# Two transformer blocks with RWKV, sparse attention, cross attention and feed-forward

A Trainium2 kernel in Tile, and a series of changes to it. Each change is traced through the code, then its result is given.

`Gen` emits the whole network, much of it as generators, and `weave` interleaves those generators in code order by accumulated cost. Weights stream in through `wsplit`, which splits each block into high and low F32R parts, so that `gemm_g` forms every product from three TensorE matmuls into one PSUM tile. ScalarE and VectorE evacuate PSUM into SBUF tiles, and intermediate results pass between phases through DRAM scratch tensors. Each SBUF tile that `f` makes takes a slot of its tag from an open pool, each PSUM tile takes a bank from `g.banks`, and the framework's dependency tracking orders the accesses. In phase `pa2` the sparse attention stream runs beside `right()`, which traces the RWKV chains and then the `branch` product that reads their output.

## The inputs

The reference program's inputs, by name, type and shape:

~~~text
x: float32 [1, 512, 1024]
norm_mix: float32 [1, 1024]
w_in: float32 [1, 1024, 2048]
w_pool: float32 [1, 4, 128, 128]
pool_scale: float32 [1, 512]
w_out: float32 [1, 1024, 1024]
norm_mlp: float32 [1, 1024]
w_up: float32 [1, 1024, 4096]
w_down: float32 [1, 4096, 1024]
norm_final: float32 [1024]
mem_2: float32 [1, 256, 1024]
rel_bias_2: float32 [32, 16]
norm_mix_2: float32 [1, 1024]
w_in_2: float32 [1, 1024, 8016]
rwkv_mu_2: float32 [1, 3360]
rwkv_w0_2: float32 [1, 1024]
rwkv_w2_2: float32 [1, 64, 1024]
rwkv_a0_2: float32 [1, 1024]
rwkv_a2_2: float32 [1, 64, 1024]
rwkv_g2_2: float32 [1, 160, 1024]
rwkv_kk_2: float32 [1, 1024]
rwkv_ka_2: float32 [1, 1024]
rwkv_rk_2: float32 [1, 16, 64]
rwkv_lnx_w_2: float32 [1, 1024]
rwkv_lnx_b_2: float32 [1, 1024]
nsa_q_gain_2: float32 [1, 64]
nsa_k_gain_2: float32 [1, 3, 64]
cmp_pe_k_2: float32 [1, 32, 64]
cmp_pe_v_2: float32 [1, 32, 64]
cmp_w1_k_2: float32 [1, 2048, 256]
cmp_w2_k_2: float32 [1, 256, 64]
cmp_w1_v_2: float32 [1, 2048, 256]
cmp_w2_v_2: float32 [1, 256, 64]
w_branch_rwkv_2: float32 [1, 1024, 1024]
w_branch_nsa_2: float32 [1, 1024, 1024]
w_mix_out_2: float32 [1, 1024, 1024]
norm_cross_2: float32 [1, 1024]
norm_mem_2: float32 [1, 1024]
ca_wq_2: float32 [1, 1024, 1024]
ca_wkv_2: float32 [1, 1024, 2048]
ca_q_gain_2: float32 [1, 256]
ca_k_gain_2: float32 [1, 256]
ca_wo_2: float32 [1, 1024, 1024]
norm_ffn_2: float32 [1, 1024]
ffn_up_2: float32 [1, 1024, 5632]
ffn_conv_2: float32 [1, 3, 2816]
ffn_conv_b_2: float32 [1, 2816]
ffn_down_2: float32 [1, 2816, 1024]
~~~

## The kernel

This version passes the check below. Parts that the changes do not touch are left out, as marked.

~~~python
from contextlib import ExitStack, contextmanager
import numpy as np
import concourse.bass as bass
import concourse.tile as tile
from concourse import mybir
F32 = mybir.dt.float32
F32R = mybir.dt.float32r
I32 = mybir.dt.int32
AF = mybir.ActivationFunctionType
OP = mybir.AluOpType
AX = mybir.AxisListType
PSUM = bass.MemoryType.PSUM
T = 512
D = 1024
EPS = 1e-6
BIG = 1e30
EM = float(np.exp(-0.5))
def vec_layout():
    cols, n = {}, 0
    for name, k in [("norm_mix", 8), ("norm_mlp", 8), ("norm_final", 8), ("pool_scale", 4),
                    ("norm_mix_2", 8), ("mu", 27), ("w0", 8), ("a0", 8), ("kk", 8), ("ka", 8),
                    ("rk", 8), ("lnx_w", 8), ("lnx_b", 8), ("q_gain", 1), ("k_gain", 3),
# ... lines 23 to 27 left out
VC, NV = vec_layout()
class Gen:
    def __init__(self, tc, A, out, ctx):
        self.tc, self.nc, self.A, self.out, self.ctx = tc, tc.nc, A, out, ctx
        self.n = 0
        self.sx = ""
        self.turn, self.bd, self.pools, self.right = {}, {}, [], []
    def pool(self, name, bufs, **k):
        return self.ctx.enter_context(self.tc.tile_pool(name=name, bufs=bufs, **k))
    def f(self, tag="f", dt=F32, shape=(128, T)):
        self.n += 1
        for t in (tag + self.sx, tag, "f" + self.sx, "f"):
            for pool, bufs in self.pools[::-1]:
                if t in bufs:
                    return pool.tile(list(shape), dt, name=f"{tag}_{self.n}", tag=t, bufs=bufs[t])
    def weave(self, *streams):
        live = [[0.0, i, n, g, c] for i, (n, g, c) in enumerate(streams)]
        while live:
            for s in sorted(live, key=lambda s: s[:2]):
                self.sx = s[2]
                try:
                    w = next(s[3])
                except StopIteration:
                    live.remove(s)
                    break
                if w is not None:
                    s[0] += w / s[4]
                    break
        self.sx = ""
    def run(self, gen):
        for _ in gen:
            pass
    def open_r(self, **bufs):
        c = self.tc.tile_pool(name=f"r{self.n}", bufs=1, side="right", reuse_waits="tile")
        p = c.__enter__()
        self.pools.insert(0, (p, bufs))
        self.right.append(c)
        return p
    def close_r(self):
        self.right.pop().__exit__(None, None, None)
        del self.pools[0]
    def open_x(self, **bufs):
        self.xp = self.open_r(**bufs)
        return [self.xtile(k, F32) for k in range(8)]
    def xtile(self, k, dt):
        self.n += 1
        return self.xp.tile([128, T], dt, name=f"x{k}_{self.n}", tag=f"x{k}", bufs=1)
    def reserve(self, **widths):
        for t, w in widths.items():
            self.f(t, shape=(128, w))
    def const(self, name, shape, dt=F32):
        return self.pools[-1][0].tile(list(shape), dt, name=name, tag=name, bufs=1)
    def ps(self, tag):
        self.n += 1
        tag = tag + self.sx if tag + self.sx in self.banks else tag
        tags = self.banks[tag]
        self.turn[tag] = self.turn.get(tag, -1) + 1
        t = tags[self.turn[tag] % len(tags)]
        return self.pp.tile([128, 512], F32, name=f"ps{tag}_{self.n}", tag=t, bufs=1)
    def vec(self, name, i=0):
        c = VC[name] + i
        return self.vt[:, c:c + 1]
    @contextmanager
    def phase(self, name, **bufs):
        with self.tc.tile_pool(name=name, bufs=1, reuse_waits="tile") as p:
            self.pools.append((p, bufs))
            yield
            self.pools.pop()
    def setup(self):
# ... lines 97 to 102 left out
        self.vt = self.cp.tile([128, NV], F32, name="vt")
        self.zer = self.cp.tile([1, 128], F32R, name="zer")
        self.nc.vector.memset(self.zer.bitcast(F32), 0.0)
        self.ident = self.cp.tile([128, 128], F32, name="ident")
        self.ones = self.cp.tile([128, 128], F32, name="ones")
        self.blk = self.cp.tile([128, 2, 64], F32, name="blk")
# ... lines 109 to 111 left out
    def rsqrt(self, dst, x, n):
# ... lines 113 to 119 left out
        for _ in range(3):
            v.tensor_tensor(t, dst, dst, OP.mult)
            v.tensor_tensor(t, t, h, OP.mult)
            v.scalar_tensor_tensor(dst, t, 1.5, dst, OP.add, OP.mult)
    def split(self, src, tag="act", scale=None):
        nc = self.nc
        h, l = self.f(tag, F32R), self.f(tag, F32R)
        if scale is None:
            nc.scalar.copy(h, src)
            nc.vector.tensor_tensor(l, src, h.bitcast(F32), OP.subtract)
        else:
            nc.scalar.activation(h, src, AF.Copy, scale=scale)
            nc.vector.scalar_tensor_tensor(l, src, scale, h.bitcast(F32), OP.mult, OP.subtract)
        return h, l
# ... lines 134 to 158 left out
    def bcast(self, col, n=T, tag="f"):
        nc = self.nc
        p = self.ps("n")
        for i in range(n // 128):
            nc.tensor.transpose(p[:, i * 128:(i + 1) * 128], col[:, i:i + 1].to_broadcast([128, 128]), self.ident)
        r = self.f(tag)
        nc.scalar.copy(r[:, :n], p[:, :n])
        return r
    def wload(self, src, n):
        ws = self.f("ws", shape=(128, 1024))
        self.nc.sync.dma_start(ws[:, :n], src)
        return ws
    def wsplit(self, src, n, ws=None):
        nc = self.nc
        if ws is None:
            ws = self.wload(src, n)
        wh, wl = self.f("wh", F32R, (128, 1024)), self.f("wl", F32R, (128, 1024))
        nc.scalar.copy(wh[:, :n], ws[:, :n])
        nc.vector.tensor_tensor(wl[:, :n], ws[:, :n], wh[:, :n].bitcast(F32), OP.subtract)
        return wh, wl
    def gemm(self, *a, **k):
        self.run(self.gemm_g(*a, **k))
    def gemm_g(self, W, tiles, acts, evac, k0=0, n=T):
        nc = self.nc
        K = len(acts)
        for t in tiles:
            p = self.ps("g")
            for c in range(0, K, 8):
                kc = min(8, K - c)
                wh, wl = self.wsplit(W[t][:, (k0 + c) * 128:(k0 + c + kc) * 128], kc * 128)
                for k in range(kc):
                    h, l = acts[c + k]
                    s = slice(k * 128, k * 128 + 128)
                    last = c + k == K - 1
                    nc.tensor.matmul(p[:, :n], wh[:, s], h[:, :n], start=c + k == 0, stop=False)
                    nc.tensor.matmul(p[:, :n], wh[:, s], l[:, :n], start=False, stop=False)
                    nc.tensor.matmul(p[:, :n], wl[:, s], h[:, :n], start=False, stop=last)
            evac(t, p)
            yield K * 3 * n / 2400
    def gemm_tok(self, *a, **k):
        self.run(self.gemm_tok_g(*a, **k))
    def gemm_tok_g(self, W, acts, evac, toks=4, ws=None):
        nc = self.nc
        K = len(acts)
        ps = []
        for _ in range(0, toks, 2):
            p = self.ps("g")
            nc.tensor.matmul(p, self.zer, self.zer[:, :1].to_broadcast([1, 512]), start=True, stop=False)
            ps += [p[:, :256], p[:, 256:]]
        for c in range(0, K, 4):
            wh, wl = self.wsplit(W[:, 256 * c:256 * c + 1024], 1024, None if c else ws)
            for k in range(4):
                h, l = acts[c + k]
                ws = slice(256 * k, 256 * k + 256)
                for t in range(toks):
                    s = slice(t * 128, t * 128 + 128)
                    last = c + k == K - 1 and t % 2 == 1
                    nc.tensor.matmul(ps[t], h[:, s], wh[:, ws], start=False, stop=False)
                    nc.tensor.matmul(ps[t], l[:, s], wh[:, ws], start=False, stop=False)
                    nc.tensor.matmul(ps[t], h[:, s], wl[:, ws], start=False, stop=last)
        for t in range(toks):
            evac(t, ps[t])
        yield K * 3 * toks * 256 / 2400
    def q_stack(self, q, par, scale):
        nc = self.nc
        st = self.f("qst", F32R)
        a = slice(64 * par, 64 * par + 64)
        b = slice(64 - 64 * par, 128 - 64 * par)
        nc.scalar.activation(st[a], q[a], AF.Copy, scale=scale)
        nc.vector.scalar_tensor_tensor(st[b], q[a], scale, st[a].bitcast(F32), OP.mult, OP.subtract)
        return st
    def k_stack(self, k, par):
        t = self.f("ld")
        for b in range(2):
            self.nc.sync.dma_start(t[64 * b:64 * b + 64], k[64 * par:64 * par + 64])
        return self.split(t, tag="kst")
    def attend(self, qst, kst, bias, V, o, first, last, gate=None):
        nc = self.nc
        kh, kl = kst
        st = self.f("sm", shape=(128, 32))
        m, s, r = st[:, 0:4], st[:, 4:8], st[:, 8:12]
        P = []
        for i in range(4):
            w = 128 * (i + 1)
            ps = self.ps("a")
            qt = qst[:, i * 128:i * 128 + 128]
            nc.tensor.matmul(ps[:, :w], qt, kh[:, :w], start=True, stop=False)
            nc.tensor.matmul(ps[:, :w], qt, kl[:, :w], start=False, stop=True)
            pt = self.f("p")
            nc.vector.tensor_tensor_reduce(pt[:, :w], ps[:, :w], bias[:, 512 - w:], 1.0, 3e38, OP.add, OP.min,
                                           m[:, i:i + 1])
            nc.scalar.activation(pt[:, :w], pt[:, :w], AF.Exp, bias=m[:, i:i + 1], scale=-1.0,
                                 accum_out=s[:, i:i + 1])
            P.append(pt)
        nc.vector.reciprocal(r, s)
        if gate is not None:
            nc.vector.tensor_tensor(r, r, gate, OP.mult)
        for i, pt in enumerate(P):
            w = 128 * (i + 1)
            if i == 3:
                nc.scalar.activation(pt[:, :w], pt[:, :w], AF.Copy, scale=r[:, i:i + 1])
            else:
                nc.vector.tensor_scalar(pt[:, :w], pt[:, :w], r[:, i:i + 1], None, op0=OP.mult)
        for j in range(4):
            w = 512 - 128 * j
            ps = self.ps("b")
            for i in range(j, 4):
                nc.tensor.transpose(ps[:, (i - j) * 128:(i - j + 1) * 128], P[i][:, j * 128:j * 128 + 128], self.ident)
            ph, pl = self.f("pt", F32R), self.f("pt", F32R)
            nc.scalar.copy(ph[:, :w], ps[:, :w])
            nc.vector.tensor_tensor(pl[:, :w], ps[:, :w], ph[:, :w].bitcast(F32), OP.subtract)
            nc.tensor.matmul(o[:, j * 128:], V(j), ph[:, :w], start=first and j == 0, stop=False)
            nc.tensor.matmul(o[:, j * 128:], V(j), pl[:, :w], start=False, stop=last and j == 3)
    def o_evac(self, O, o, par):
        nc = self.nc
        a = slice(64 * par, 64 * par + 64)
        b = slice(64 - 64 * par, 128 - 64 * par)
        t = self.f("ot")
        nc.scalar.copy(t[a], o[b])
        nc.vector.tensor_tensor(O[a], o[a], t[a], OP.add)
    def v_evac(self, VT, p, heads, rcol):
        nc = self.nc
        src = p[:, :heads * 64].rearrange("p (h d) -> p h d", d=64)
        dst = VT.rearrange("p (h s d) -> p h s d", s=2, d=64)
        nc.scalar.activation(dst[:, :, 0], src, AF.Copy, scale=rcol)
        nc.vector.scalar_tensor_tensor(dst[:, :, 1], src, rcol, dst[:, :, 0].bitcast(F32), OP.mult, OP.subtract)
    def xsplit(self, x, gain):
        xs = []
        for k in range(8):
            h, l, g = self.f("xh", F32R), self.f("xl", F32R), self.vec(gain, k)
            self.nc.scalar.activation(h, x[k], AF.Copy, scale=g)
            self.nc.vector.scalar_tensor_tensor(l, x[k], g, h.bitcast(F32), OP.mult, OP.subtract)
            xs.append((h, l))
        return xs
    def block1(self):
# ... lines 294 to 296 left out
        for k in range(8):
            nc.sync.dma_start(x[k], A["xT"][k * 128:(k + 1) * 128])
            if k == 0:
                nc.sync.dma_start(self.vt, A["vec"])
                ws = self.wload(A["w_v"][0][:, :1024], 1024)
            if k == 4:
                nc.sync.dma_start(self.ident, A["ident"])
                nc.vector.memset(self.ones, 1.0)
        inv = self.const("invcnt", [128, 64])
        wp = self.const("wp", [128, 4, 128])
        xs = self.xsplit(x, "norm_mix")
        cat = {}
        with self.phase("att", VT=8, qk=6, p=6, pt=6, kst=4, qst=2, bias=2, ld=1):
            self.mixer1(x, xs, cat, inv, wp, ws)
        def evac_res(t, p):
            nc.vector.tensor_tensor(x[t], p, x[t], OP.add)
        self.gemm(A["w_out"], range(8), [cat[k] for k in range(8)], evac_res)
        gf = self.vt[:, VC["norm_final"]:VC["norm_final"] + 8]
        gf2 = self.const("gf2", [128, 8])
        nc.vector.tensor_tensor(gf2, gf, gf, OP.mult)
        def evac_last(t, p):
            evac_res(t, p)
            s = acc[0] if t == 0 else self.f("sq")
            nc.scalar.activation(s, x[t], AF.Square)
            if t == 0:
                nc.vector.tensor_scalar(acc[1], s, gf2[:, 0:1], None, op0=OP.mult)
            else:
                nc.vector.scalar_tensor_tensor(acc[1], s, gf2[:, t:t + 1], acc[1], OP.mult, OP.add)
                nc.vector.tensor_tensor(acc[0], acc[0], s, OP.add)
# ... lines 326 to 332 left out
                def evac_up(t, p):
                    a = self.f("f")
                    nc.scalar.activation(a, p, AF.Relu)
                    nc.vector.tensor_tensor(a, a, rs2, OP.mult)
                    nc.scalar.activation(a, a, AF.Square)
                    hid.append(self.split(a, tag="act" if t % 16 < 8 else "hid"))
# ... lines 339 to 343 left out
            def others():
                yield from self.cross_v()
                yield from self.cross_k([3])
# ... lines 347 to 349 left out
    def mixer1(self, x, xs, cat, inv, wp, ws):
        nc, A = self.nc, self.A
        VT, col = {}, []
        def evac_v(i):
            def ev(t, p):
                if not col:
                    col.append(self.norm_stats(x))
                VT[i, t] = self.f("VT", F32R)
                self.v_evac(VT[i, t], p, 4, col[0][:, t:t + 1])
            return ev
# ... lines 360 to 368 left out
        def evac(t, p):
            q = self.f("qk")
            nc.vector.tensor_tensor(q, p, rs, OP.mult)
            qk[t] = q
        def pairs():
            for pr in range(4):
                while 4 + pr not in qk:
                    yield None
                O = self.f("o")
# ... lines 378 to 409 left out
        def rest():
            yield from self.gemm_g(A["w_qku"], [2, 6, 3, 7], xs, evac)
            yield from self.gemm_g(A["w_qku"], range(8, 12), xs, evac_u)
        self.weave(("", pairs(), 48.0), ("", rest(), 30.0))
    def block2(self, x, acc, xs):
# ... lines 415 to 426 left out
        self.colf = self.cp.tile([128, 4], F32, name="colf")
# ... lines 428 to 445 left out
    def shifted(self, p, mu):
        nc = self.nc
        y = self.f("rkv")
        nc.scalar.activation(y, p, AF.Copy, scale=self.mu1[:, mu:mu + 1])
        nc.vector.scalar_tensor_tensor(y[:, 1:], p[:, :T - 1], self.vec("mu", mu), y[:, 1:], OP.mult, OP.add)
        return y
    def rwkv_consts(self):
# ... lines 453 to 467 left out
        nc.vector.memset(self.lead[:, 0:520:65], 1.0)
    def head_stats(self, sq, scale, eps, floor=None):
        nc = self.nc
        p = self.ps("n")
# ... lines 472 to 486 left out
    def rwkv_low(self, xs):
        nc, V, S = self.nc, self.nc.vector, self.nc.scalar
        st = {n: self.const(n, [128, T], F32R) for n in ("stw", "sta", "g0h", "g0l", "g1s")}
        def evac0(t, p):
            z = self.shifted(p, 24 + t)
            if t == 0:
                S.activation(z[0:64], z[0:64], AF.Tanh)
                S.copy(st["stw"][0:64], z[0:64])
                V.tensor_tensor(st["stw"][64:128], z[0:64], st["stw"][0:64].bitcast(F32), OP.subtract)
                S.copy(st["sta"][64:128], z[64:128])
                V.tensor_tensor(st["sta"][0:64], z[64:128], st["sta"][64:128].bitcast(F32), OP.subtract)
                return
            if t == 2:
                nc.sync.dma_start(self.gtd, z)
            n = 128 if t == 1 else 32
            S.activation(z[:n], z[:n], AF.Tanh, scale=0.5)
            V.tensor_scalar(z[:n], z[:n], 0.5, 0.5, op0=OP.mult, op1=OP.add)
            h = st["g0h"] if t == 1 else st["g1s"]
            l = st["g0l"] if t == 1 else st["g1s"][32:64]
            S.copy(h[:n], z[:n])
            V.tensor_tensor(l[:n], z[:n], h[:n].bitcast(F32), OP.subtract)
            if t == 2:
                S.copy(st["g1s"][64:96], z[:32])
        yield from self.gemm_g(self.A["w_in2"], range(3), xs, evac0)
        self.st = st
    def rwkv_fronts(self, xs):
        for pr in range(8):
            yield from self.rwkv_front(pr, xs, pr % 2, pr // 2)
            if pr % 2:
                self.rwkv_solve(pr // 2)
                yield 1.0
    def rwkv_state(self):
        nc, A = self.nc, self.A
        self.rp = self.pools[-1][0]
        zero = lambda n, w: self.const(n, [128, w])
        self.yr = [zero(f"yr{i}", 1024).rearrange("p (h c t) -> p h c t", h=2, c=8) for i in range(2)]
        self.ne, self.et = (zero(n, 512).rearrange("p (c t) -> p c t", c=4) for n in ("ne", "et"))
        for t in (self.yr[0][:64], self.yr[1][:64], self.ne, self.et):
            nc.gpsimd.memset(t, 0.0)
        self.cen = self.const("cen", [128, 64])
        nc.sync.dma_start(self.cen, A["cen"])
        self.decay = self.const("decay", [128, 8, 2, 8])
    def rwkv_backs(self):
        for h in range(2):
            self.nc.sync.dma_start(self.decay[64:, :, h], self.decd[:, 64 * h:64 * h + 64].rearrange("r k c -> k r c"))
        ops = yield from self.rwkv_operands(0)
        last = iter(())
        for pr in range(8):
            out = {}
            def operands():
                if pr < 7:
                    out["ops"] = yield from self.rwkv_operands(pr + 1)
            live = [self.rwkv_chain(pr, out, *ops), operands(), last]
            while live:
                for g in list(live):
                    try:
                        yield next(g)
                    except StopIteration:
                        live.remove(g)
            last = self.rwkv_finish(pr, *out["y"])
            ops = out.get("ops")
        yield from last
    def rwkv_front(self, pr, xs, j, b):
        nc, A, V, S = self.nc, self.A, self.nc.vector, self.nc.scalar
        z = {}
        def evac(t, p):
            i = (t - 3) // 8
            z[i] = self.shifted(p, i * 8 + pr)
# ... lines 555 to 560 left out
        def lora(n, s):
            p = self.ps("a")
            nc.tensor.matmul(p, wh[:, s:s + 128], st[n], start=True, stop=False)
            nc.tensor.matmul(p, wl[:, s:s + 128], st[n], start=False, stop=True)
            return p
# ... lines 566 to 600 left out
        AR = self.f("ar", shape=(128, 1024)).rearrange("p (e c t) -> p e c t", e=2, t=64)
# ... lines 602 to 604 left out
        KB = self.f("kb", shape=(128, 1024)).rearrange("p (c e t) -> p c e t", c=8, e=2)
# ... lines 606 to 609 left out
        TA, TR = (self.f("lt", shape=(128, 1024)).rearrange("p (h c t) -> p h c t", h=2, c=8) for _ in range(2))
# ... lines 611 to 631 left out
    def rwkv_solve(self, b):
# ... lines 633 to 639 left out
        Y = self.f("ys").rearrange("p (c s) -> p c s", s=32)
        pr = self.f("yp")
        nc.sync.dma_start(Y, self.A["y0"])
        for t in range(1, 32):
# ... lines 644 to 648 left out
        dst = self.ydr[b].rearrange("n (i two) s -> two n i s", two=2)
        for par in range(2):
            nc.gpsimd.dma_start(dst[par], Y[64 * par:64 * par + 64])
    def rwkv_operands(self, pr):
        nc, V, S = self.nc, self.nc.vector, self.nc.scalar
        j, b = pr % 2, pr // 2
        dma = nc.sync.dma_start
        tags = iter(("bk",) * 3 if j else ("ws", "wh", "wl"))
        big = lambda t: self.f(t, shape=(128, 1024)).rearrange("p (h c t) -> p h c t", h=2, c=8)
        fl = lambda a: a.rearrange("p h c t -> p (h c t)")
        KB = self.f("kb", shape=(128, 1024)).rearrange("p (c n) -> p c n", c=8)
        dma(KB.rearrange("p c n -> p (c n)"), self.kbd[pr])
        v = self.f("v")
        dma(v, self.vgd[pr, 0])
        L1, L3, L4 = big(next(tags)), big(next(tags)), big(next(tags))
        VS, VU, YR = big("vs"), big("vu"), self.yr[j]
        Y0, Y1, X0 = (self.f("yc", shape=(128, 128)).rearrange("p (c s) -> p c s", s=32) for _ in range(3))
        src = self.ydr[b].rearrange("(j k n) r s -> j k r n s", j=2, k=2)[j]
        for k in range(2):
            r = slice(32 * k, 32 * k + 32)
            dma(YR[r].rearrange("p h c t -> p (h c) t")[:, :, r], src[k])
        ta = self.tad[pr].rearrange("p (h c t) -> p h c t", h=2, c=8)
        for g in range(4):
            h, c2, r = g // 2, g % 2, slice(32 * g, 32 * g + 32)
            ch = slice(8 * h + c2, 8 * h + 8, 2)
            dma(Y0[r], src[0][:, ch])
            dma(Y1[r], src[1][:, ch])
            dma(self.ne[r, :, r], ta[64:96, h, c2::2, 32:])
        for h in range(2):
            a = slice(64 * h, 64 * h + 64)
            dma(YR[64:, h], self.vgd[pr, 7][a].rearrange("p (c t) -> p c t", c=8))
            dma(L1[64:, h], self.vgd[pr, 6][a].rearrange("p (c t) -> p c t", c=8))
        dma(fl(L1)[:64], self.tad[pr][:64])
        dma(fl(L4), self.trd[pr])
# ... lines 683 to 691 left out
        for h in range(2):
# ... lines 693 to 697 left out
            yield 0.9
        dma(fl(VU)[:64], fl(VS)[:64])
        p = self.ps("a").rearrange("p (c t) -> p c t", c=4)
        for c in range(4):
            nc.tensor.matmul(p[:, c, :32], self.ne[:, c], X0[:, c], start=True, stop=True)
        for g in range(4):
            r = slice(32 * g, 32 * g + 32)
            S.copy(self.et[r, :, r], p[r, :, :32])
        p = self.ps("a").rearrange("p (c t) -> p c t", c=4)
        for c in range(4):
            nc.tensor.matmul(p[:, c, :32], self.et[:, c], Y1[:, c], start=True, stop=True)
        for g in range(4):
            r = slice(32 * g, 32 * g + 32)
            S.copy(YR[:32, g // 2, g % 2::2, 32:], p[r, :, :32])
        yield 2.0
        return L1, L3, L4, VS, VU, YR
    def rwkv_chain(self, pr, out, L1, L3, L4, VS, VU, YR):
        nc, V, S = self.nc, self.nc.vector, self.nc.scalar
        Y = self.f("y", shape=(128, 1024)).rearrange("p (c n) -> p c n", c=8)
        for c in range(8):
            p = self.ps("b").rearrange("p (e h t) -> p e h t", e=4, h=2)[:64]
            n = 128 if c else 64
            for h in range(2):
                nc.tensor.matmul(p[:, 0, h], L1[:n, h, c], VS[:n, h, c], start=True, stop=True)
            rhs = self.f("rh", shape=(128, 128)).rearrange("p (h t) -> p h t", h=2)[:64]
            S.copy(rhs, p[:, 0])
            for h in range(2):
                nc.tensor.matmul(p[:, 1, h], YR[:64, h, c], rhs[:, h], start=True, stop=True)
            V.tensor_copy(VU[64:, :, c], p[:, 1])
            if c < 7:
                for h in range(2):
                    nc.tensor.matmul(p[:, 2, h], L3[:, h, c], VU[:, h, c], start=True, stop=True)
                d = self.decay[64:, pr, :, c:c + 1].to_broadcast([64, 2, 64])
                S2 = VS[64:, :, c + 1]
                if c == 0:
                    V.tensor_tensor(S2, p[:, 2], d, OP.mult)
                else:
                    V.tensor_tensor(S2, p[:, 2], VS[64:, :, c], OP.add)
                    V.tensor_tensor(S2, S2, d, OP.mult)
            if c % 4 == 0:
                yp = self.ps("o").rearrange("p (c h v) -> p c h v", c=4, h=2)[:64]
            for h in range(2):
                y = yp[:, c % 4, h]
                nc.tensor.matmul(y, L4[:, h, c], VU[:, h, c], start=True, stop=c == 0)
                if c:
                    nc.tensor.matmul(y, YR[64:, h, c], VS[64:, h, c], start=False, stop=True)
            if c % 4 == 3:
                S.copy(Y[:64, c - 3:c + 1].rearrange("p c n -> p (c n)"), yp.rearrange("p c h v -> p (c h v)"))
            yield 1.2
        g, bv = self.f("vgb"), self.f("vgb")
        nc.sync.dma_start(g, self.vgd[pr, 1])
        nc.sync.dma_start(bv, self.vgd[pr, 2])
        out["y"] = Y[:64], g, bv
    def rwkv_finish(self, pr, Y, g, bv):
        nc, V, S = self.nc, self.nc.vector, self.nc.scalar
        sq = self.f("y", shape=(128, 1024))[:64]
        S.activation(sq, Y.rearrange("p c n -> p (c n)"), AF.Square)
        st = self.f("sm", shape=(128, 32))[:64]
        ms, col = st[:, 0:16], st[:, 16:32]
        V.tensor_reduce(ms, sq.rearrange("p (g v) -> p g v", v=64), AX.X, OP.add)
        V.tensor_scalar(ms, ms, 1.0 / 64, 64e-5, op0=OP.mult, op1=OP.add)
        self.rsqrt(col, ms, 16)
        Yv = Y.rearrange("p c (h v) -> p (c h) v", h=2)
        V.tensor_tensor(Yv, Yv, col[:, :, None].to_broadcast([64, 16, 64]), OP.mult)
        yield 1.0
        p = self.ps("a")
        for c in range(8):
            nc.tensor.transpose(p[:, 64 * c:64 * c + 64], Y[:, c], self.ident[:64, :64])
        y = self.f("yo")
        S.activation(y, p, AF.Identity, bias=self.vec("lnx_b", pr), scale=self.vec("lnx_w", pr))
        V.tensor_tensor(y, y, bv, OP.add)
        V.tensor_tensor(y, y, g, OP.mult)
        nc.sync.dma_start(self.yrd[pr], y)
        if "y_r" in self.dbg:
            nc.sync.dma_start(self.dbg["y_r"][pr * 128:(pr + 1) * 128], y)
        yield 2.2
    def projections(self, xs):
        nc, A, S = self.nc, self.A, self.nc.scalar
        W = A["w_in2"]
        def plain(t, p):
            z = self.f("f")
            S.copy(z, p)
            nc.gpsimd.dma_start(self.kvd[t - 35], z)
        yield from self.gemm_g(W, range(35, 39), xs, plain)
        yield from self.nsa_compressed()
        def normed(t, p):
            gain = self.vec("q_gain") if t < 35 else self.vec("k_gain", 1 if t < 41 else 2)
            z = self.head_norm(p, gain)
            nc.gpsimd.dma_start(self.qd[t - 27] if t < 35 else self.kvd[t - 35], z)
        yield from self.gemm_g(W, range(39, 43), xs, normed)
        for gp in range(2):
            def evac_v(t, p):
                z = self.f("f")[:, :256]
                S.copy(z, p)
                nc.gpsimd.dma_start(self.vd[gp, t], z)
            yield from self.gemm_tok_g(A["w_vsw"][gp], xs, evac_v)
        yield from self.gemm_g(W, range(27, 35), xs, normed)
    def merge_gates(self, xs, tiles):
        def evac(t, p):
            z = self.f("f")
            self.nc.scalar.activation(z, p, AF.Tanh, scale=0.5)
            self.nc.gpsimd.dma_start(self.zmd[t - 43], z)
        yield from self.gemm_g(self.A["w_in2"], tiles, xs, evac)
    def nsa_consts(self):
# ... lines 802 to 824 left out
        nc.scalar.copy(self.gt, p.rearrange("p (i g) -> p i g", i=4)[:, :, 32:80])
    def compress(self, src, which):
        nc, A, V, S = self.nc, self.A, self.nc.vector, self.nc.scalar
        blk = [self.f("blk", shape=(128, 1024)).rearrange("p (j g n) -> p j g n", j=8, g=4) for _ in range(2)]
# ... lines 829 to 861 left out
    def head_norm(self, p, gain):
# ... lines 863 to 868 left out
        return z
    def nsa(self):
        nc, A, V, S = self.nc, self.A, self.nc.vector, self.nc.scalar
        for gp in range(2):
            yield from self.nsa_groups(gp, *self.cmp)
    def nsa_compressed(self):
        nc, A, V, S = self.nc, self.A, self.nc.vector, self.nc.scalar
        k = lambda n, w: self.rp.tile([128, w], F32R, name=n, tag=n, bufs=1)
        self.cmp = kc2, vc = (k("kch", 128), k("kcl", 128)), k("vc", 512).rearrange("p (g s d) -> p g s d", g=4, s=2)
        self.gt = self.rp.tile([128, 4, 48], F32, name="gt", tag="gt", bufs=1)
# ... lines 879 to 882 left out
        def load(i):
            t = self.f("src")
            nc.sync.dma_start(t, self.kvd[i])
            return t
# ... lines 887 to 914 left out
        yield 1.0
    def norm_col(self, sq):
        nc = self.nc
        n = sq.shape[0]
        p = self.ps("n")
        nc.tensor.matmul(p[:, 0:1], sq, self.ones[:n, :1], start=True, stop=True)
        ms, col = self.f("sm", shape=(128, 32))[:, :1], self.f("col", shape=(128, 8))
        nc.vector.tensor_scalar(ms, p[:, 0:1], 1.0 / n, EPS, op0=OP.mult, op1=OP.add)
        self.rsqrt(col[:, :1], ms, 1)
        return col
    def nsa_groups(self, gp, kc, vc):
        nc, A, V, S = self.nc, self.A, self.nc.vector, self.nc.scalar
        kst = {}
        for br in (1, 2):
            for par in range(2):
                kst[br, par] = self.k_stack(self.kvd[2 + 2 * br + gp], par)
        VT = self.f("vt", F32R, (128, 4 * 4 * 128)).rearrange("p (t k n) -> p t k n", t=4, k=4)
        for t2 in range(2):
            z = self.f("ld").rearrange("p (t k d) -> p t k d", t=2, d=64)
            for t in range(2):
                nc.sync.dma_start(z[:, t].rearrange("p k d -> p (k d)"), self.vd[gp, 2 * t2 + t])
            v = VT[:, 2 * t2:2 * t2 + 2]
            S.copy(v[:, :, :, 0:64], z)
            V.tensor_tensor(v[:, :, :, 64:128], z, v[:, :, :, 0:64].bitcast(F32), OP.subtract)
        for gl in range(2):
            g = 2 * gp + gl
            qst = {}
            for i in range(2):
                q = self.f("ld")
                nc.sync.dma_start(q, self.qd[2 * g + i])
                for par in range(2):
                    qst[2 * i + par] = self.q_stack(q, par, -0.125)
            cb = self.f("ld")
            nc.sync.dma_start(cb, bass.AP(tensor=self.gfd.tensor, offset=self.gfd.offset + 4 * g * 1056 + 513,
                                          ap=[[1056, 4], [-16, 32], [1, 512]]))
            kz = self.f("kz", F32R, (128, 448)).rearrange("p (i n) -> p i n", i=2)
            nc.gpsimd.memset(kz.bitcast(F32), 0.0)
            for i, k in enumerate(kc):
                S.copy(kz[:, i, 96:128], k[:, 32 * g:32 * g + 32].bitcast(F32))
            ps = self.ps("a")
            for h in range(4):
                for i in range(2):
                    nc.tensor.matmul(ps, kz[:, i, 96 - 32 * h:224 - 32 * h], qst[h], start=h + i == 0, stop=h + i == 4)
            V.tensor_tensor(cb, ps, cb, OP.add)
            ps = self.ps("b")
# ... lines 960 to 978 left out
            for i in range(4):
                nc.tensor.transpose(ps[:, i * 128:i * 128 + 128], e[:, i * 128:i * 128 + 128], self.ident)
            pc = self.split(ps, tag="pc")
            yield 6.0
            O = None
            for h in range(4):
                hd = 4 * g + h
                par = h % 2
                if par == 0:
                    O = self.f("o")
                bias = self.f("bias")
                nc.sync.dma_start(bias, bass.AP(tensor=self.grd.tensor, offset=self.grd.offset + hd * 128 * 640 + 127,
                                                ap=[[639, 128], [1, 512]]))
                o = self.ps("o")
                hs = slice(32 * h, 32 * h + 32)
                for i in range(2):
                    nc.tensor.matmul(o, vc[hs, g].rearrange("p s d -> p (s d)"), pc[i][hs], start=i == 0, stop=False)
                for br in (1, 2):
                    kv = 2 * (br - 1) + gl
                    self.attend(qst[h], kst[br, gl], bias, lambda j: VT[:, j, kv], o,
                                False, br == 2, gate=self.gt[:, :, 3 * hd + br])
                    yield 3.6
                self.o_evac(O, o, par)
                if par == 1:
                    pr = hd // 2
                    nc.sync.dma_start(self.ynd[pr], O)
                    if "y_n" in self.dbg:
                        nc.sync.dma_start(self.dbg["y_n"][pr * 128:(pr + 1) * 128], O)
    def branch(self, W, src, gates, dst, tags=("act",) * 8, f="f", gb="gb"):
        nc, V = self.nc, self.nc.vector
        y = []
        for k in range(8):
            t = self.f(f)
            nc.sync.dma_start(t, src[k])
            if tags[k] == "act":
                y.append(self.split(t))
            else:
                hl = self.f(tags[k], F32R, (128, 1024))
                h, l = hl[:, :512], hl[:, 512:]
                nc.scalar.copy(h, t)
                V.tensor_tensor(l, t, h.bitcast(F32), OP.subtract)
                y.append((h, l))
        def evac(n, p):
            g = self.f(gb)
            nc.sync.dma_start(g, self.zmd[gates + n])
            V.scalar_tensor_tensor(g, g, 1.0, p, OP.add, OP.mult)
            dst(n, g)
        yield from self.gemm_g(W, range(8), y, evac)
    def mix(self):
        nc, A, V = self.nc, self.A, self.nc.vector
        mg = []
        def merge(n, g):
            t = self.f("gb")
            nc.sync.dma_start(t, self.brd[n])
            V.tensor_tensor(g, g, t, OP.add)
            mg.append(self.split(g, tag="act", scale=0.5))
        self.run(self.branch(A["w_br_n"], self.ynd, 8, merge))
        x = self.open_x()
        for k in range(8):
            nc.sync.dma_start(x[k], self.x2d[k])
        rs = self.bcast(self.colf)
        for k in range(8):
            V.scalar_tensor_tensor(x[k], x[k], self.vec("norm_final", k), rs, OP.mult, OP.mult)
            if "first" in self.dbg:
                nc.sync.dma_start(self.dbg["first"][k * 128:(k + 1) * 128], x[k])
        def evac_res(t, p):
            V.tensor_tensor(x[t], p, x[t], OP.add)
            if "h1" in self.dbg:
                nc.sync.dma_start(self.dbg["h1"][t * 128:(t + 1) * 128], x[t])
        self.gemm(A["w_mix"], range(8), mg, evac_res)
        self.x = x
# ... lines 1050 to 1073 left out
            def evac(t, p):
                a = self.f("cz")[:, :256]
                V.tensor_tensor(a, p[:, :256], rs[:, :256], OP.mult)
                z.append(a)
# ... lines 1078 to 1087 left out
            def evac_v(t, p):
                a = self.f("cz")[:, :256]
                S.activation(a, p, AF.Copy, scale=col[:, t:t + 1])
                nc.sync.dma_start(self.cvd[t, h // 2, :, 256 * (h % 2):256 * (h % 2) + 256], a)
            yield from self.gemm_tok_g(A["w_cav"][h], ms, evac_v, toks=2)
    def cross(self):
        nc, A, V, S = self.nc, self.A, self.nc.vector, self.nc.scalar
        x = self.x
        K, VX = [], {}
# ... lines 1097 to 1110 left out
        for h in range(4):
            z = []
            def evac(t, p):
                a = self.f("f")
                V.tensor_tensor(a, p, rs, OP.mult)
                z.append(a)
# ... lines 1117 to 1124 left out
            P = []
# ... lines 1126 to 1151 left out
        def evac_res(t, p):
            V.tensor_tensor(x[t], p, x[t], OP.add)
            if "h2" in self.dbg:
                nc.sync.dma_start(self.dbg["h2"][t * 128:(t + 1) * 128], x[t])
# ... lines 1156 to 1174 left out
            def evac_b(t, p):
                V.tensor_tensor(hid[n], hid[n], p, OP.mult)
                hid[n] = self.split(hid[n], scale=0.5)
            self.gemm(A["w_fup"], [22 + n], xs, evac_b)
        def evac_out(t, p):
            y = self.f("f")
            V.tensor_tensor(y, p, x[t], OP.add)
            nc.sync.dma_start(self.out[t * 128:(t + 1) * 128], y)
        self.gemm(A["w_fdn"], range(8), hid, evac_out)
def emit(tc, A, out, dbg={}):
    nc = tc.nc
    with ExitStack() as ctx:
        g = Gen(tc, A, out, ctx)
        g.dbg = dbg
        scr = lambda n, s: setattr(g, n, nc.dram_tensor(n, s, F32, kind="Internal").ap())
        for n, s in dict(x2d=(8, 128, T), yrd=(8, 128, T), ynd=(8, 128, T), gtd=(128, T), gfd=(16, 1056),
                         grd=(16, 128, 640), adr=(4, 2, 4, 8, 32, 32), ydr=(4, 64, 32, 32), decd=(8, 128, 8), kbd=(8, 128, 1024), trd=(8, 128, 1024), tad=(8, 128, 1024), vgd=(8, 8, 128, T),
                         kvd=(8, 128, T), qd=(8, 128, T), vd=(2, 4, 128, 256), zmd=(16, 128, T), brd=(8, 128, T),
                         ckd=(8, 128, 256), cvd=(2, 2, 128, T)).items():
            scr(n, s)
        g.setup()
        with g.phase("b1", act=16, f=3, sq=4, rs=3):
            xs = g.block1()
        g.banks = {"g": "01", "g_p": "23", "a": "45", "n": "6", "n_p": "7", "b": "67"}
        g.close_r()
        with g.phase("rec"):
            g.rwkv_state()
            with g.phase("pa1", f=7, src_p=2, blk=2, cw=2, lt=3, kb=1, rkv=6, ar=1, cum=2, cx=1, ys=1, yp=1, f_p=4, cx_p=1, ws_p=2, wh_p=2, wl_p=2, **{"as": 1}):
                g.rwkv_consts()
                g.reserve(rkv=512, f=512, cum=520, cx=512, ar=1024, kb=1024, lt=1024, ys=512, yp=512, src_p=512, blk=1024,
                          cw=1024, cx_p=512, f_p=512, ws_p=1024, wh_p=1024, wl_p=1024, **{"as": 1024})
                g.run(g.rwkv_low(xs))
                def others():
                    yield from g.projections(xs)
                    yield from g.merge_gates(xs, range(43, 59))
                g.weave(("", g.rwkv_fronts(xs), 240.0), ("_p", others(), 200.0))
            g.close_r()
            g.banks = {"a": "01", "b": "23", "n": "2", "o": "4", "a_b": "5", "b_b": "6", "o_b": "7", "g_b": "56"}
            with g.phase("pa2", f=4, ld=3, qst=6, kst=8, p=8, pt=4, bias=2, pc=2, kz=2, o=2, ot=1, vt=1,
                         kb=2, v=2, bk=3, vs=2, vu=2, yc=6, vgb=4, y=3, yo=1, rh=2):
                g.reserve(kb=1024, v=512, vs=1024, vu=1024, yc=128, rh=128, ld=512, kst=512, vt=2048, qst=512, f=512, pc=512, bias=512)
                def put(n, y):
                    nc.sync.dma_start(g.brd[n], y)
                def right():
                    yield from g.rwkv_backs()
                    yield from g.branch(A["w_br_r"], g.yrd, 0, put, "kb kb vs vu bk bk bk y".split(), "vgb", "vgb")
                g.weave(("", g.nsa(), 190.0), ("_b", right(), 240.0))
        g.banks = {"g": "01", "n": "2", "a": "34", "b": "56", "o": "7"}
        with g.phase("tail", act=60, f=16, gb=3):
            g.mix()
            g.cross()
            g.ffn()
        g.close_r()
def packw(W):
    K, N = W.shape
    return np.ascontiguousarray(W.reshape(K // 128, 128, N // 128, 128).transpose(2, 1, 0, 3)).reshape(N // 128, 128, K)
def tokw(W):
    K, N = W.shape
    return np.ascontiguousarray(W.reshape(K // 128, 128, N).transpose(1, 0, 2)).reshape(128, K // 128 * N)
def bucket_table(dist):
    first = list(range(17)) + [19, 21, 24, 27, 31, 35, 40, 46, 52, 59, 67, 77, 87, 99, 113]
    b = np.searchsorted(first, np.maximum(dist, 0), side="right") - 1
    oh = (b[None, :] == np.arange(32)[:, None]) & (dist >= 0)[None]
    return oh.astype(np.float32), np.tile(np.where(dist < 0, BIG, 0.0).astype(np.float32), (16, 1))
def constants():
# ... lines 1240 to 1252 left out
    c["cen"] = (np.tile(np.eye(64), (2, 1)) - 1.0 / 64).astype(np.float32)
# ... lines 1254 to 1261 left out
def layout(inp):
# ... lines 1263 to 1272 left out
    vec = np.zeros((128, NV), np.float32)
    def put(name, arr):
        arr = np.asarray(arr).reshape(-1, 128)
        vec[:, VC[name]:VC[name] + arr.shape[0]] = arr.T
# ... lines 1277 to 1304 left out
    put("q_gain", np.tile(g["nsa_q_gain_2"][0], 2))
    put("k_gain", np.tile(g["nsa_k_gain_2"][0][:, None], (1, 2, 1)))
# ... lines 1307 to 1330 left out
def kernel(**inputs):
# ... lines 1332 to 1335 left out
    A = {k: nc.dram_tensor("in_" + k, v.shape, F32, kind="ExternalInput").ap() for k, v in arrays.items()}
    out = nc.dram_tensor("out_0", (D, T), F32, kind="ExternalOutput").ap()
# ... lines 1338 to 1342 left out
~~~

## The check

Each version is built for the chip and then run in the instruction-level simulator with its race detector on. The run must end, and the outputs must be finite and agree with the reference within bounds. A version can fail by a data race (a PSUM bank conflict among them), a semaphore race, a deadlock, NaN or inf, wrong values, a read of memory that it has not written, or a refusal by the build. The simulator fills memory that was never written with NaN and refuses most reads of bytes that still belong to an earlier tile. Tile gives a tile its slot at its first write; tiles of one tag take their slots in the order in which the code first writes them, while other ready work may be reordered; a deadlock over slots is found when the kernel is built.

## Change 1, to the kernel above

~~~diff
--- before.py
+++ after.py
@@ -713,44 +713,48 @@
         return L1, L3, L4, VS, VU, YR
     def rwkv_chain(self, pr, out, L1, L3, L4, VS, VU, YR):
         nc, V, S = self.nc, self.nc.vector, self.nc.scalar
-        Y = self.f("y", shape=(128, 1024)).rearrange("p (c n) -> p c n", c=8)
-        for c in range(8):
+        Yt = self.f("y", shape=(128, 1280))
+        Y = Yt[:64].rearrange("p (c n) -> p c n", c=10)
+        for c in range(9):
             p = self.ps("b").rearrange("p (e h t) -> p e h t", e=4, h=2)[:64]
+            if c:
+                for h in range(2):
+                    nc.tensor.matmul(p[:, 0, h], L4[:, h, c - 1], VU[:, h, c - 1], start=True, stop=c == 1)
+                    if c > 1:
+                        nc.tensor.matmul(p[:, 0, h], YR[64:, h, c - 1], VS[64:, h, c - 1], start=False, stop=True)
+            if c == 8:
+                S.copy(Y[:, 7], p[:, 0].rearrange("p h t -> p (h t)"))
+                break
             n = 128 if c else 64
             for h in range(2):
-                nc.tensor.matmul(p[:, 0, h], L1[:n, h, c], VS[:n, h, c], start=True, stop=True)
-            rhs = self.f("rh", shape=(128, 128)).rearrange("p (h t) -> p h t", h=2)[:64]
-            S.copy(rhs, p[:, 0])
+                nc.tensor.matmul(p[:, 1, h], L1[:n, h, c], VS[:n, h, c], start=True, stop=True)
+            r = 8 + c % 2
+            if c:
+                S.copy(Y[:, c - 1:r + 1:r + 1 - c], p[:, 0:2].rearrange("p e h t -> p e (h t)"))
+            else:
+                S.copy(Y[:, r], p[:, 1].rearrange("p h t -> p (h t)"))
+            rhs = Y[:, r].rearrange("p (h t) -> p h t", h=2)
             for h in range(2):
-                nc.tensor.matmul(p[:, 1, h], YR[:64, h, c], rhs[:, h], start=True, stop=True)
-            V.tensor_copy(VU[64:, :, c], p[:, 1])
+                nc.tensor.matmul(p[:, 2, h], YR[:64, h, c], rhs[:, h], start=True, stop=True)
+            V.tensor_copy(VU[64:, :, c], p[:, 2])
             if c < 7:
                 for h in range(2):
-                    nc.tensor.matmul(p[:, 2, h], L3[:, h, c], VU[:, h, c], start=True, stop=True)
+                    nc.tensor.matmul(p[:, 3, h], L3[:, h, c], VU[:, h, c], start=True, stop=True)
                 d = self.decay[64:, pr, :, c:c + 1].to_broadcast([64, 2, 64])
                 S2 = VS[64:, :, c + 1]
                 if c == 0:
-                    V.tensor_tensor(S2, p[:, 2], d, OP.mult)
+                    V.tensor_tensor(S2, p[:, 3], d, OP.mult)
                 else:
-                    V.tensor_tensor(S2, p[:, 2], VS[64:, :, c], OP.add)
+                    V.tensor_tensor(S2, p[:, 3], VS[64:, :, c], OP.add)
                     V.tensor_tensor(S2, S2, d, OP.mult)
-            if c % 4 == 0:
-                yp = self.ps("o").rearrange("p (c h v) -> p c h v", c=4, h=2)[:64]
-            for h in range(2):
-                y = yp[:, c % 4, h]
-                nc.tensor.matmul(y, L4[:, h, c], VU[:, h, c], start=True, stop=c == 0)
-                if c:
-                    nc.tensor.matmul(y, YR[64:, h, c], VS[64:, h, c], start=False, stop=True)
-            if c % 4 == 3:
-                S.copy(Y[:64, c - 3:c + 1].rearrange("p c n -> p (c n)"), yp.rearrange("p c h v -> p (c h v)"))
             yield 1.2
         g, bv = self.f("vgb"), self.f("vgb")
         nc.sync.dma_start(g, self.vgd[pr, 1])
         nc.sync.dma_start(bv, self.vgd[pr, 2])
-        out["y"] = Y[:64], g, bv
-    def rwkv_finish(self, pr, Y, g, bv):
+        out["y"] = Yt, g, bv
+    def rwkv_finish(self, pr, Yt, g, bv):
         nc, V, S = self.nc, self.nc.vector, self.nc.scalar
-        sq = self.f("y", shape=(128, 1024))[:64]
+        Y, sq = Yt[:64, :1024].rearrange("p (c n) -> p c n", c=8), Yt[64:, :1024]
         S.activation(sq, Y.rearrange("p c n -> p (c n)"), AF.Square)
         st = self.f("sm", shape=(128, 32))[:64]
         ms, col = st[:, 0:16], st[:, 16:32]
@@ -1013,8 +1017,8 @@
             if tags[k] == "act":
                 y.append(self.split(t))
             else:
-                hl = self.f(tags[k], F32R, (128, 1024))
-                h, l = hl[:, :512], hl[:, 512:]
+                hl = self.f(tags[k], F32R, (128, 1280 if tags[k] == "y" else 1024))
+                h, l = hl[:, :512], hl[:, 512:1024]
                 nc.scalar.copy(h, t)
                 V.tensor_tensor(l, t, h.bitcast(F32), OP.subtract)
                 y.append((h, l))
@@ -1211,8 +1215,8 @@
             g.close_r()
             g.banks = {"a": "01", "b": "23", "n": "2", "o": "4", "a_b": "5", "b_b": "6", "o_b": "7", "g_b": "56"}
             with g.phase("pa2", f=4, ld=3, qst=6, kst=8, p=8, pt=4, bias=2, pc=2, kz=2, o=2, ot=1, vt=1,
-                         kb=2, v=2, bk=3, vs=2, vu=2, yc=6, vgb=4, y=3, yo=1, rh=2):
-                g.reserve(kb=1024, v=512, vs=1024, vu=1024, yc=128, rh=128, ld=512, kst=512, vt=2048, qst=512, f=512, pc=512, bias=512)
+                         kb=2, v=2, bk=3, vs=2, vu=2, yc=6, vgb=4, y=2, yo=1):
+                g.reserve(kb=1024, v=512, vs=1024, vu=1024, yc=128, ld=512, kst=512, vt=2048, qst=512, f=512, pc=512, bias=512)
                 def put(n, y):
                     nc.sync.dma_start(g.brd[n], y)
                 def right():
~~~

The change has `rwkv_chain` compute the previous chunk's output in the same PSUM tile as the current chunk, evacuate both into a 1280-column `y` tile, drop `rh`, and put `sq` in that tile's upper partitions. Two things are to be checked: whether each strided copy into `Y` writes exactly rows `c - 1` and `r`, and whether two `y` slots cover all `Yt` tiles live together.

With `r = 8 + c % 2`, the slice `Y[:, c - 1:r + 1:r + 1 - c]` starts at `c - 1` and steps by `r - (c - 1)`, so its second index is `r`. A third would be `2r - c + 1`, past the stop because `c` is at most 7 and `r` at least 8; for `c = 7` the rows are 6 and 9. The source `p[:, 0:2]` supplies two rows of 128. The Trainium skill's PSUM page says a starting matmul clears bits, not data, and each head's accumulating pair ends before the next start. Pass 8 writes row 7, so rows 0 to 7 are all filled.

The loop over `live` empties before the next pair starts. Inside it only the `Yt` of `pr` and the one that `rwkv_finish` handles for `pr - 1` are accessed, and `sq` lies in the latter's upper half. That tile's last access, the transposes, precedes the next pair's first write. `yield from last` ends pair 7 before `branch` writes its single `y` operand. Two slots suffice, and 2 × 1280 columns replace 3 × 1024 plus 2 × 128.

Verdict: it passes the check.

Result: the version passed the check.

## Change 2, on top of change 1

~~~diff
--- before.py
+++ after.py
@@ -1221,7 +1221,7 @@
                     nc.sync.dma_start(g.brd[n], y)
                 def right():
                     yield from g.rwkv_backs()
-                    yield from g.branch(A["w_br_r"], g.yrd, 0, put, "kb kb vs vu bk bk bk y".split(), "vgb", "vgb")
+                    yield from g.branch(A["w_br_r"], g.yrd, 0, put, "kb kb vs vu bk bk bk bk".split(), "vgb", "vgb")
                 g.weave(("", g.nsa(), 190.0), ("_b", right(), 240.0))
         g.banks = {"g": "01", "n": "2", "a": "34", "b": "56", "o": "7"}
         with g.phase("tail", act=60, f=16, gb=3):
~~~

The change gives the eighth operand of the `w_br_r` branch the tag `bk` in place of `y`. Two things are to be checked: whether the `bk` slots suffice for every `bk` tile that `branch` holds until its `gemm_g` ends, and whether the `bk` tiles of the last odd `rwkv_operands` call are released before `branch` first writes that tag.

The list names `bk` at operands 4, 5, 6 and 7, while `pa2` declares `bk=3`. The halves of each `hl` are appended to `y`, and `gemm_g(W, range(8), y, evac)` reads all eight operands for every output, so a `bk` tile keeps readers until output 7. The fourth tile's first write is `nc.scalar.copy(h, t)` at `k = 7`, and three tiles already hold the tag.

The `L1`, `L3` and `L4` of pair 7 also carry `bk`. Their last readers are matmuls of `rwkv_chain`, and the loop over `live` empties before `yield from last` and `branch`. Those three slots come free and go to operands 4 to 6.

The circle then closes. The copy at `k = 7` needs one of operands 4 to 6 to finish output 7. Output 0 lacks its `k = 7` matmuls, so `evac(0)` cannot finish. `"g_b": "56"` gives two banks, so output 2 waits for output 0's bank, and output 7 is never reached. One `vgb` slot stays with the uncopied `t` and three with waiting gates. Nothing releases a slot, and the build deadlocks.

Verdict: it deadlocks.

Result: the version deadlocked.

~~~text
DeadlockException: Deadlock detected!
Tile ws_2837_14133 (needed by I-14134, InstDMACopy from kernel.py::169) is waiting for a slot of tag 'ws' of pool 'weights' (bufs=2); all of that tag's slots are held by ws_2782_13917, ws_2811_14029.
Tile wh_2783_13919 (needed by I-13921, InstTensorCopy from kernel.py::176) is waiting for a slot of tag 'wh' of pool 'weights' (bufs=2); all of that tag's slots are held by wh_2727_13701, wh_2757_13815.
Tile bk_2724_13695 (needed by I-13696, InstTensorCopy from kernel.py::1022) is waiting for a slot of tag 'bk' of pool 'pa2' (bufs=3); all of that tag's slots are held by bk_2718_13680, bk_2720_13685, bk_2722_13690.
[cut]
~~~

## Change 3, on top of change 1

This one passes the check and is taken as given; a later change starts from it.

~~~diff
--- before.py
+++ after.py
@@ -237,28 +237,25 @@
         kh, kl = kst
         st = self.f("sm", shape=(128, 32))
         m, s, r = st[:, 0:4], st[:, 4:8], st[:, 8:12]
-        P = []
-        for i in range(4):
+        Pt = self.f("p", shape=(128, 1280))
+        P = [Pt[:, 64 * i * (i + 1):64 * (i + 1) * (i + 2)] for i in range(4)]
+        for i, pt in enumerate(P):
             w = 128 * (i + 1)
             ps = self.ps("a")
             qt = qst[:, i * 128:i * 128 + 128]
             nc.tensor.matmul(ps[:, :w], qt, kh[:, :w], start=True, stop=False)
             nc.tensor.matmul(ps[:, :w], qt, kl[:, :w], start=False, stop=True)
-            pt = self.f("p")
-            nc.vector.tensor_tensor_reduce(pt[:, :w], ps[:, :w], bias[:, 512 - w:], 1.0, 3e38, OP.add, OP.min,
+            nc.vector.tensor_tensor_reduce(pt, ps[:, :w], bias[:, 512 - w:], 1.0, 3e38, OP.add, OP.min,
                                            m[:, i:i + 1])
-            nc.scalar.activation(pt[:, :w], pt[:, :w], AF.Exp, bias=m[:, i:i + 1], scale=-1.0,
-                                 accum_out=s[:, i:i + 1])
-            P.append(pt)
+            nc.scalar.activation(pt, pt, AF.Exp, bias=m[:, i:i + 1], scale=-1.0, accum_out=s[:, i:i + 1])
         nc.vector.reciprocal(r, s)
         if gate is not None:
             nc.vector.tensor_tensor(r, r, gate, OP.mult)
         for i, pt in enumerate(P):
-            w = 128 * (i + 1)
             if i == 3:
-                nc.scalar.activation(pt[:, :w], pt[:, :w], AF.Copy, scale=r[:, i:i + 1])
+                nc.scalar.activation(pt, pt, AF.Copy, scale=r[:, i:i + 1])
             else:
-                nc.vector.tensor_scalar(pt[:, :w], pt[:, :w], r[:, i:i + 1], None, op0=OP.mult)
+                nc.vector.tensor_scalar(pt, pt, r[:, i:i + 1], None, op0=OP.mult)
         for j in range(4):
             w = 512 - 128 * j
             ps = self.ps("b")
@@ -306,7 +303,7 @@
         wp = self.const("wp", [128, 4, 128])
         xs = self.xsplit(x, "norm_mix")
         cat = {}
-        with self.phase("att", VT=8, qk=6, p=6, pt=6, kst=4, qst=2, bias=2, ld=1):
+        with self.phase("att", VT=8, qk=6, p=2, pt=6, kst=4, qst=2, bias=2, ld=1):
             self.mixer1(x, xs, cat, inv, wp, ws)
         def evac_res(t, p):
             nc.vector.tensor_tensor(x[t], p, x[t], OP.add)
@@ -928,10 +925,6 @@
         return col
     def nsa_groups(self, gp, kc, vc):
         nc, A, V, S = self.nc, self.A, self.nc.vector, self.nc.scalar
-        kst = {}
-        for br in (1, 2):
-            for par in range(2):
-                kst[br, par] = self.k_stack(self.kvd[2 + 2 * br + gp], par)
         VT = self.f("vt", F32R, (128, 4 * 4 * 128)).rearrange("p (t k n) -> p t k n", t=4, k=4)
         for t2 in range(2):
             z = self.f("ld").rearrange("p (t k d) -> p t k d", t=2, d=64)
@@ -942,6 +935,7 @@
             V.tensor_tensor(v[:, :, :, 64:128], z, v[:, :, :, 0:64].bitcast(F32), OP.subtract)
         for gl in range(2):
             g = 2 * gp + gl
+            kst = {br: self.k_stack(self.kvd[2 + 2 * br + gp], gl) for br in (1, 2)}
             qst = {}
             for i in range(2):
                 q = self.f("ld")
@@ -999,7 +993,7 @@
                     nc.tensor.matmul(o, vc[hs, g].rearrange("p s d -> p (s d)"), pc[i][hs], start=i == 0, stop=False)
                 for br in (1, 2):
                     kv = 2 * (br - 1) + gl
-                    self.attend(qst[h], kst[br, gl], bias, lambda j: VT[:, j, kv], o,
+                    self.attend(qst[h], kst[br], bias, lambda j: VT[:, j, kv], o,
                                 False, br == 2, gate=self.gt[:, :, 3 * hd + br])
                     yield 3.6
                 self.o_evac(O, o, par)
@@ -1213,15 +1207,15 @@
                     yield from g.merge_gates(xs, range(43, 59))
                 g.weave(("", g.rwkv_fronts(xs), 240.0), ("_p", others(), 200.0))
             g.close_r()
-            g.banks = {"a": "01", "b": "23", "n": "2", "o": "4", "a_b": "5", "b_b": "6", "o_b": "7", "g_b": "56"}
-            with g.phase("pa2", f=4, ld=3, qst=6, kst=8, p=8, pt=4, bias=2, pc=2, kz=2, o=2, ot=1, vt=1,
-                         kb=2, v=2, bk=3, vs=2, vu=2, yc=6, vgb=4, y=2, yo=1):
+            g.banks = {"a": "01", "b": "23", "n": "2", "o": "4", "a_b": "5", "b_b": "6", "g_b": "56"}
+            with g.phase("pa2", f=3, ld=3, qst=4, kst=6, p=2, pt=4, bias=2, pc=2, kz=1, o=2, ot=1, vt=1,
+                         kb=1, v=1, bk=3, vs=2, vu=2, yc=6, vgb=4, y=2, yo=1):
                 g.reserve(kb=1024, v=512, vs=1024, vu=1024, yc=128, ld=512, kst=512, vt=2048, qst=512, f=512, pc=512, bias=512)
                 def put(n, y):
                     nc.sync.dma_start(g.brd[n], y)
                 def right():
                     yield from g.rwkv_backs()
-                    yield from g.branch(A["w_br_r"], g.yrd, 0, put, "kb kb vs vu bk bk bk y".split(), "vgb", "vgb")
+                    yield from g.branch(A["w_br_r"], g.yrd, 0, put, "kb y vs vu bk bk bk y".split(), "vgb", "vgb")
                 g.weave(("", g.nsa(), 190.0), ("_b", right(), 240.0))
         g.banks = {"g": "01", "n": "2", "a": "34", "b": "56", "o": "7"}
         with g.phase("tail", act=60, f=16, gb=3):
~~~

## Change 4, on top of change 1

~~~diff
--- before.py
+++ after.py
@@ -1017,8 +1017,8 @@
             if tags[k] == "act":
                 y.append(self.split(t))
             else:
-                hl = self.f(tags[k], F32R, (128, 1280 if tags[k] == "y" else 1024))
-                h, l = hl[:, :512], hl[:, 512:1024]
+                hl = self.f(tags[k], F32R, (128, 1024))
+                h, l = hl[:, :512], hl[:, 512:]
                 nc.scalar.copy(h, t)
                 V.tensor_tensor(l, t, h.bitcast(F32), OP.subtract)
                 y.append((h, l))
@@ -1215,13 +1215,13 @@
             g.close_r()
             g.banks = {"a": "01", "b": "23", "n": "2", "o": "4", "a_b": "5", "b_b": "6", "o_b": "7", "g_b": "56"}
             with g.phase("pa2", f=4, ld=3, qst=6, kst=8, p=8, pt=4, bias=2, pc=2, kz=2, o=2, ot=1, vt=1,
-                         kb=2, v=2, bk=3, vs=2, vu=2, yc=6, vgb=4, y=2, yo=1):
-                g.reserve(kb=1024, v=512, vs=1024, vu=1024, yc=128, ld=512, kst=512, vt=2048, qst=512, f=512, pc=512, bias=512)
+                         kb=2, v=2, bk=3, vs=2, vu=2, yc=6, vgb=4, y=3, yo=1, rh=2):
+                g.reserve(kb=1024, v=512, vs=1024, vu=1024, yc=128, rh=128, ld=512, kst=512, vt=2048, qst=512, f=512, pc=512, bias=512)
                 def put(n, y):
                     nc.sync.dma_start(g.brd[n], y)
                 def right():
                     yield from g.rwkv_backs()
-                    yield from g.branch(A["w_br_r"], g.yrd, 0, put, "kb kb vs vu bk bk bk y".split(), "vgb", "vgb")
+                    yield from g.branch(A["w_br_r"], g.yrd, 0, put, "kb kb vs vu bk bk bk bk".split(), "vgb", "vgb")
                 g.weave(("", g.nsa(), 190.0), ("_b", right(), 240.0))
         g.banks = {"g": "01", "n": "2", "a": "34", "b": "56", "o": "7"}
         with g.phase("tail", act=60, f=16, gb=3):
~~~

The change makes every tagged `hl` tile in `branch` 1024 columns wide, moves the eighth operand from `y` to `bk`, sets `y=3`, and declares and reserves `rh` again. Two things are to be checked: whether the `bk` slots suffice for all `bk` operands held through `gemm_g`, and whether `pa2` fits in SBUF with three 1280-column `y` slots and two `rh` slots.

Operands 4 to 7 of `branch` now all carry `bk`, and the phase still says `bk=3`. The list `y` keeps every `(h, l)` pair for `gemm_g`, whose eight outputs each read all eight operands. The copy that first writes operand 7 therefore needs a slot that operands 4, 5 and 6 give up only after output 7.

Output 0 cannot finish without its matmuls on operand 7, so `evac(0)` never frees its PSUM bank. With `"g_b": "56"`, outputs 0 and 1 hold both banks and the matmuls of output 2 cannot start, so output 7 stays out of reach. The `t` of operand 7 keeps one of four `vgb` slots and the gates of outputs 0 to 2 keep the rest. Weight tiles back up behind the same matmuls.

At the second place, `y` grows from 2 × 1280 to 3 × 1280 columns and `rh` adds 2 × 128, together 1536 columns or 6 KiB per partition. None of these bytes serves tag `bk`, and the operand list no longer names `y`, so the width change there touches no tile. Three slots face four tiles live together, and the circle cannot open.

Verdict: it deadlocks.

Result: the version deadlocked.

~~~text
DeadlockException: Deadlock detected!
Tile ws_2838_14134 (needed by I-14135, InstDMACopy from kernel.py::169) is waiting for a slot of tag 'ws' of pool 'weights' (bufs=2); all of that tag's slots are held by ws_2783_13918, ws_2812_14030.
Tile wh_2784_13920 (needed by I-13922, InstTensorCopy from kernel.py::176) is waiting for a slot of tag 'wh' of pool 'weights' (bufs=2); all of that tag's slots are held by wh_2728_13702, wh_2758_13816.
Tile bk_2725_13696 (needed by I-13697, InstTensorCopy from kernel.py::1022) is waiting for a slot of tag 'bk' of pool 'pa2' (bufs=3); all of that tag's slots are held by bk_2719_13681, bk_2721_13686, bk_2723_13691.
[cut]
~~~

## Change 5, on top of change 3

~~~diff
--- before.py
+++ after.py
@@ -1011,8 +1011,8 @@
             if tags[k] == "act":
                 y.append(self.split(t))
             else:
-                hl = self.f(tags[k], F32R, (128, 1280 if tags[k] == "y" else 1024))
-                h, l = hl[:, :512], hl[:, 512:1024]
+                hl = self.f(tags[k], F32R, (128, 1024))
+                h, l = hl[:, :512], hl[:, 512:]
                 nc.scalar.copy(h, t)
                 V.tensor_tensor(l, t, h.bitcast(F32), OP.subtract)
                 y.append((h, l))
~~~

The change makes every tagged `hl` tile in `branch` 1024 columns wide, including those of tag `y`, and takes `l` as all columns from 512 on. Two things are to be checked: whether a 1024-column `hl` can take a `y` slot that earlier held a 1280-column `Yt` once that tile is released, and whether `h` and `l` are each 512 columns wide for every tag.

`rwkv_chain` asks for `self.f("y", shape=(128, 1280))` and `branch` for a `y` tile of 1024 columns, and both resolve to tag `y` of `pa2` with two slots. Slots of a tag are sized to its largest tile, here 1280 columns or 5120 bytes per partition, and the smaller tile needs 4096. The transposes in `rwkv_finish` are the last access to each `Yt`. Pair 6's run inside the loop over `live` for pair 7, and pair 7's run in `yield from last`. `right()` reaches `branch` only after both, so the operands at `k = 1` and `k = 7` find the two slots released.

For every tag outside `act` the tile now spans columns 0 to 1023. `hl[:, :512]` and `hl[:, 512:]` are therefore 512 columns each, the width of `t`, which takes the default shape `(128, T)` with `T = 512`. The ScalarE copy fills all of `h` and the VectorE subtraction fills all of `l`. `gemm_g` reads `h[:, :n]` and `l[:, :n]` with `n = 512`. The slot's last 256 columns lie outside the tile, so every byte read was written by this tile's own instructions.

Verdict: it passes the check.

Result: the version passed the check.
